# A change to a kernel

A Trainium2 kernel in Tile. Each change is traced through the code before it is run; then its result is given, and at the end why.

## The inputs

From the reference program:

~~~python
D_MODEL = 1024
BATCH = 1
SEQ = 512
DEPTH = 1
CHUNK = 64
EPS = 1e-6
D_A = D_MODEL
CONV_A = 3
D_B = D_MODEL
LRU_HEADS = 16
LRU_BW = D_B // LRU_HEADS
CONV_B = 4
LRU_C = 8.0
D_C = D_MODEL
RWKV_HEAD = 64
RWKV_HEADS = D_C // RWKV_HEAD
R_W = 64
R_A = 64
R_V = 32
R_G = 128
LNX_EPS = RWKV_HEAD * 1e-5
D_FF = 4 * D_MODEL
N_BRANCH = 3
COLS_A = 3 * D_A
COLS_B = 2 * D_B
COLS_GATE = N_BRANCH * D_MODEL
COLS_C = 3 * D_C + R_W + R_A + R_G
N_IN = COLS_A + COLS_B + COLS_GATE + COLS_C
DEPTH_2 = 2
GRID_W = 64
Q_BLOCK = 128
ROPE_THETA = 10000.0
MLA_HEADS = 8
MLA_Q_LORA = 512
MLA_KV_LORA = 256
MLA_NOPE = 64
MLA_ROPE = 32
MLA_V = 64
GQA_Q_HEADS = 8
GQA_KV_HEADS = 2
GQA_HEAD_DIM = 64
DIFF_HEADS = 8
DIFF_QK = 64
DIFF_V = 2 * DIFF_QK
REL_BUCKETS = 32
REL_MAX_DIST = 128
MOE_GROUPS = 4
MOE_EXPERTS_PER_GROUP = 8
MOE_EXPERTS = MOE_GROUPS * MOE_EXPERTS_PER_GROUP
MOE_TOP_K = 2
MOE_HIDDEN = 512
MOE_BLOCK = 128
AB_IN = sum(AB_SPLITS)
C_OUT = DIFF_HEADS * DIFF_V
def setup_inputs(seed=0):
    out = dict(first_inputs(seed))
    for name, value in second_inputs(seed + 1).items():
        if name != "x":
            out[name + "_2"] = value
    return out
def setup_inputs(seed=0):
    import zlib
    import numpy as np
    out = dict(_drawn_inputs(seed))
    spreads = {}
    factors = {'merge_b': 8.0,
     'lru_conv_b': 5.93,
     'lru_ba': 8.0,
     'lru_bi': 8.0,
     'rwkv_w2': 8.0,
     'rwkv_a0': 3.889,
     'rwkv_a2': 3.914,
     'rwkv_kk': 3.74,
     'rwkv_ka': 3.554,
     'rwkv_lnx_g': 3.142,
     'rwkv_lnx_b': 8.0,
     'norm_mix_2': 8.0,
     'norm_ffn_2': 4.076,
     'ab_q_a_norm_2': 8.0,
     'ab_w_qb_2': 3.135,
     'ab_kv_a_norm_2': 8.0,
     'ab_mla_qn_2': 8.0,
     'ab_mla_kn_2': 8.0,
     'ab_gqa_qn_2': 8.0,
     'ab_gqa_kn_2': 8.0,
     'c_qn_2': 8.0,
     'c_kn_2': 8.0,
     'c_lam_q1_2': 6.641,
     'c_lam_k1_2': 3.791,
     'c_lam_q2_2': 5.016,
     'c_lam_k2_2': 200.0,
     'c_subln_2': 8.0,
     'moe_b_group_2': 5.707,
     'moe_b_expert_2': 7.805}
    for name, (base, spread) in spreads.items():
        noise = np.random.default_rng([zlib.crc32(name.encode()), seed]).standard_normal(out[name].shape)
        drawn = base * np.exp(spread * noise) if base else spread * noise
        out[name] = __import__('jax').numpy.asarray(drawn.astype(out[name].dtype))
    for name, factor in factors.items():
        out[name] = (out[name] * factor).astype(out[name].dtype)
    return out
~~~

## The kernel

This version passes the check below. Parts that the changes do not touch are left out, as marked.

~~~python
import math
from contextlib import ExitStack
import numpy as np
import concourse.bass as bass
import concourse.tile as tile
from concourse import mybir
F32 = mybir.dt.float32
F32R = mybir.dt.float32r
I32 = mybir.dt.int32
AF = mybir.ActivationFunctionType
ALU = mybir.AluOpType
AX = mybir.AxisListType
PSUM = bass.MemoryType.PSUM
DRAM = bass.MemoryType.DRAM
P = 128
# ... lines 16 to 18 left out
L = 32
FIRST_ORDER = [(n[0], int(n[1])) for n in "a0 r0 r1 a1 r2 r3 a2 c0 c1 r4 r5 a3 a4 c2 c3 r6 r7 a5 c4 c5 a6 a7 c6 c7".split()]
NCH = T // L
# ... lines 22 to 35 left out
def lay_out_first(i):
# ... lines 37 to 52 left out
    for j in range(NJ):
        for o in (base, base + D, base + 2 * D, D, 2 * D, 0, 3 * D, 4 * D, 5 * D, 6 * D, 7 * D):
            order.append(np.arange(o + j * P, o + (j + 1) * P))
    win = np.stack([np.ascontiguousarray(w_in[:, o]).reshape(NJ, P, P).transpose(1, 0, 2).reshape(P, D) for o in order])
    bd = []
    for n in ("lru_wa", "lru_wi"):
# ... lines 59 to 63 left out
        bd.append(b)
# ... lines 65 to 74 left out
def shape_constants():
    ident = np.eye(P, dtype=np.float32)
# ... lines 77 to 79 left out
    s, t = np.meshgrid(np.arange(L), np.arange(L), indexing="ij")
    m = np.concatenate([(s < t), (s <= t)], axis=1).astype(np.float32)
    mask = np.tile(m, (4, 1))
    reset = np.zeros((P, NCH, L + 1), np.float32)
    reset[:, :, 0] = 1
    return dict(ident=ident, blk=blk, mask=mask, reset=reset.reshape(P, -1))
class Ctx:
    pass
def split3(nc, hi, lo, full, eng_lo=None):
    nc.scalar.activation(hi, full, AF.Copy)
# ... lines 90 to 111 left out
def weights(nc, K):
    while len(K.got) < 2 and K.plan:
# ... lines 114 to 124 left out
        K.got.append((wh, wl))
# ... lines 126 to 128 left out
def to_channels(nc, K, ps, xn, k):
    pt = ps.tile([P, T], F32, tag="mm", name="pt")
    for b in range(4):
        nc.tensor.transpose(pt[:, b * P:(b + 1) * P], xn[:, b, k * P:(k + 1) * P], K.ident)
    return pt
def channels(nc, K, ps, xn, gain, shift=None):
    for k in range(NJ):
        pt = to_channels(nc, K, ps, xn, k)
        if shift is None:
            nc.scalar.activation(K.hh[:, k], pt, AF.Copy, scale=gain(k))
# ... lines 139 to 144 left out
def first_block(tc, K, d, stage=9, dbg=None):
# ... lines 146 to 149 left out
    pool2 = lambda name, bufs=1, **k: es2.enter_context(tc.tile_pool(name=name, bufs=bufs, **k))
    cst = pool2("cst1")
    ps = pool2("ps1", 3, space=PSUM)
    psx = pool2("psx1", 2, space=PSUM)
# ... lines 154 to 165 left out
    mask = load([P, 2 * L], d["mask"], "mask", eng=nc.scalar)
    reset = load([P, NCH * (L + 1)], d["reset"], "reset", eng=nc.scalar)
    ident = K.ident
# ... lines 169 to 179 left out
    rk = pool2("rk", 4)
# ... lines 181 to 224 left out
    nc.vector.scalar_tensor_tensor(cen, blk, -1.0 / 64, ident, op0=ALU.mult, op1=ALU.add)
# ... lines 226 to 248 left out
    def side(g, wait=0):
        sides.append([g, wait])
    def shift(out, src, mu, om):
        nc.scalar.activation(out, src, AF.Copy, scale=om)
# ... lines 253 to 255 left out
    shift(xwa, o, mul[:, 0:1], oml[:, 0:1])
    nc.scalar.activation(xwa[:64], xwa[:64], AF.Tanh)
    xg = cst.tile([P, T], F32, name="xg")
    o = dense(1, "xg")
    shift(xg, o, mul[:, 1:2], oml[:, 1:2])
    nc.scalar.activation(xg, xg, AF.Tanh, scale=0.5)
    nc.vector.tensor_scalar(xg, xg, 0.5, 0.5, op0=ALU.mult, op1=ALU.add)
    NB = 2
    vz = [cst.tile([P, NCH, NB, 64], F32, name=f"vz{i}") for i in range(2)]
    psr = psc.tile([P, 2, NB, 64], F32, name="psr")
    nc.vector.memset(psr, 0.0)
    mt = {}
    m_t = {}
    def wtile(name, n=T):
        return tp.tile([P, n], F32, tag="t", name=name, bufs=K.nt)
    def wpart(src, name):
        t = tp.tile([P, src.shape[-1]], F32, tag="wj" + name, name=name)
        nc.scalar.dma_start(t, src)
        return t
    def head_sums(sq, w, c, op):
        a = psx.tile([P, 4, 2], F32, tag="x", name="hsum")
        for b in range(4):
            nc.tensor.matmul(a[:, b], sq[:, b * P:(b + 1) * P], w, start=True, stop=True)
        r = K.small.tile([P, 4, 2], F32, tag="hr", name="hr")
        nc.vector.tensor_scalar(r, a, c, None, op0=op)
        nc.gpsimd.tensor_tensor(r, r, K.mhalf.unsqueeze(1).to_broadcast([P, 4, 2]), op=ALU.pow)
        nc.vector.tensor_copy(sq.rearrange("p (c l) -> p c l", l=64),
                              r.rearrange("p b h -> p (b h)").unsqueeze(2).to_broadcast([P, 8, 64]))
        return sq
    def head_turn(rb):
        o = psx.tile([P, T], F32, tag="x", name="hrb")
        for b in range(4):
            nc.tensor.transpose(o[:, b * P:(b + 1) * P], rb[:, b * P:(b + 1) * P], ident)
        return o
    def rkv(j, st):
        jj = j % NB
        i0 = 2 + 11 * j
        t_ = {}
        def mixed(n, q):
            o = dense(i0 + q, n)
            t_[n] = wtile(n + "s")
            shift(t_[n], o, V("mu_" + n, j), DV("ommu_" + n, j))
        z = psx.tile([P, T], F32, tag="x", name="z")
        w2a2 = wpart(d["w2a2"][:, j * P:(j + 1) * P], "w2a2")
        nc.tensor.matmul(z, w2a2[:64], xwa[:64], start=True, stop=True)
        th = wtile("th")
        nc.scalar.activation(th, z, AF.Tanh, scale=0.5, bias=DV("hrwkv_w0", j))
        az = psx.tile([P, T], F32, tag="x", name="az")
        nc.tensor.matmul(az, w2a2[64:], xwa[64:], start=True, stop=True, tile_position=(64, 0))
        ta = wtile("ta")
        nc.scalar.activation(ta, az, AF.Tanh, scale=0.5, bias=DV("hrwkv_a0", j))
        mixed("k", 1)
        ks = t_["k"]
        sq = wtile("sq")
        nc.scalar.activation(sq, ks, AF.Square, scale=V("rwkv_kk", j))
        wc = rk.tile([P, NCH, L + 1], F32, tag="wc", name="wc", bufs=1)
        wi = rk.tile([P, NCH, L + 1], F32, tag="wi", name="wi", bufs=1)
        f2 = lambda t: t.rearrange("p c l -> p (c l)")
        y3 = th.rearrange("p (c l) -> p c l", l=L)
        q = wc[:, :, 1:]
        nc.gpsimd.memset(wc[:, :, 0:1], 0.0)
        nc.gpsimd.tensor_scalar(th, th, -0.5 * EC, -0.5 * EC, op0=ALU.mult, op1=ALU.add)
        nc.vector.scalar_tensor_tensor(q, y3, EXPC[4] / EXPC[5], y3, op0=ALU.add, op1=ALU.mult)
        for n in (3, 2, 1, 0):
            nc.vector.scalar_tensor_tensor(q, q, EXPC[n] / EXPC[5], y3, op0=ALU.add, op1=ALU.mult)
        nc.vector.tensor_scalar(q, q, EXPC[5], 1.0, op0=ALU.mult, op1=ALU.add)
        mixed("r", 0)
        rs = t_["r"]
        rb = head_sums(sq, blk2, 1e-24, ALU.max)
        nc.vector.tensor_tensor_scan(f2(wc), f2(wc), reset, 0.0, op0=ALU.mult, op1=ALU.add)
        nc.vector.reciprocal(wi, wc)
        nc.gpsimd.tensor_copy(st["wl"][:, jj], wc[:, :, L:L + 1].rearrange("p c l -> p (c l)"))
        kp = wtile("kp")
        nc.gpsimd.tensor_scalar(kp, ta, DV("hrwkv_ka", j), DV("1rwkv_ka", j), op0=ALU.mult, op1=ALU.add)
        nc.vector.tensor_tensor(kp, kp, ks, op=ALU.mult)
        nc.gpsimd.tensor_scalar(ta, ta, 0.5, 0.5, op0=ALU.mult, op1=ALU.add)
        mixed("v", 2)
        vs = t_["v"]
        def rest():
            rn = head_turn(rb)
# ... lines 336 to 345 stand in the diff
            nc.vector.scalar_tensor_tensor(kp, kp, V("rwkv_rk", j), rs, op0=ALU.mult, op1=ALU.mult)
            yield 4
            bo = psx.tile([P, T], F32, tag="x", name="bo")
            nc.tensor.matmul(bo, blk, kp, start=True, stop=True)
            bv = rk.tile([P, T], F32, tag="bv", name="bv")
            nc.vector.tensor_tensor(bv, bo, vs, op=ALU.mult)
            MT = rk.tile([P, NCH, 2 * L], F32, tag="MT", name="MT")
            BK = rk.tile([P, NCH, 64], F32, tag="BK", name="BK")
            for hb in range(2):
                if hb:
                    yield
                pm = psx.tile([P, 8, 2 * L], F32, tag="x", name="pm")
                for c8 in range(8):
                    if c8 == 4:
                        yield
                    c = hb * 8 + c8
# ... lines 362 to 368 stand in the diff
                q = slice(64 * h, 64 * h + L)
                nc.sync.dma_start(st["ad"][jj, h].rearrange("c s t -> s c t"), MT[q, :, 0:L])
            yield
            for hb in range(2):
                if hb:
                    yield
                pb = psx.tile([P, 8, 64], F32, tag="x", name="pb")
                for c8 in range(8):
                    if c8 == 4:
                        yield
                    c = hb * 8 + c8
                    for h in range(2):
                        q = slice(64 * h, 64 * h + 64)
                        nc.tensor.matmul(pb[q, c8], bk[q, c].rearrange("p a l -> p (a l)"), ident[q, q], start=True, stop=True,
                                         tile_position=(64 * h, 64 * h))
                nc.scalar.activation(BK[:, hb * 8:hb * 8 + 8], pb, AF.Copy)
            yield
            for hb in range(2):
                if hb:
                    yield
                pb = psx.tile([P, 8, 64], F32, tag="x", name="pvt")
                for c8 in range(8):
                    if c8 == 4:
                        yield
                    c = hb * 8 + c8
                    for h in range(2):
                        q = slice(64 * h, 64 * h + 64)
                        o = slice(64 * h + 32, 64 * h + 64)
                        nc.tensor.matmul(pb[o, c8], vs[q, c * L:(c + 1) * L], cen[q, q], start=True, stop=True,
                                         tile_position=(64 * h, 64 * h + 32))
                for h in range(2):
# ... lines 400 to 432 stand in the diff
            st["BK"].append(BK)
            st["bv"].append(bv)
        def then():
            yield from rest()
            if jj == NB - 1:
                side(batch(j // NB))
        side(then())
    def solve(st):
        n = NB * 2 * NCH
        at = tp.tile([n, L, L], F32, tag="at", name="at", bufs=1)
        xt = tp.tile([n, L, L], F32, tag="xt", name="xt", bufs=1)
        tm = tp.tile([n, L * L // 4 + 16], F32, tag="tm", name="tm", bufs=1)
        nc.sync.dma_start(at, st["ad"].rearrange("j h c s t -> (j h c) s t"))
        nc.gpsimd.memset(xt, 0.0)
        nc.gpsimd.memset(xt.rearrange("p s t -> p (s t)")[:, 0:L * L:L + 1], 1.0)
        for t in range(L - 1, 0, -1):
            w = L - t
            m = tm[:, :t * w].rearrange("p (s c) -> p s c", c=w)
            nc.vector.tensor_tensor(m, at[:, 0:t, t:t + 1].to_broadcast([n, t, w]),
                                    xt[:, t:t + 1, t:].to_broadcast([n, t, w]), op=ALU.mult)
# ... lines 453 to 494 stand in the diff
        ys = [psx.tile([P, T], F32, tag="y", name="y") for _ in range(NB)]
        heads = [(jj, h, slice(64 * h, 64 * h + 64)) for jj in range(NB) for h in range(2)]
        for c in range(NCH):
            uv = Vz[:, c]
            if c:
                for jj, h, q in heads:
                    nc.tensor.matmul(psr[64 * h:64 * h + 32, 0, jj], st["MT"][jj][q, c, 0:L], u0[q, jj], start=True, stop=True,
                                     tile_position=(64 * h, 64 * h))
                uv = tp.tile([P, NB, 64], F32, tag="uv", name="uv")
                nc.vector.tensor_tensor(uv, psr[:, 0], Vz[:, c], op=ALU.add)
            if c < NCH - 1:
                for jj, h, q in heads:
                    nc.tensor.matmul(psr[q, 1, jj], st["BK"][jj][q, c], uv[q, jj], start=True, stop=True,
                                     tile_position=(64 * h, 64 * h))
                un = tp.tile([P, NB, 64], F32, tag="un", name="un")
                wl = st["wl"][:, :, c:c + 1].to_broadcast([P, NB, 64])
                if c:
                    nc.vector.tensor_tensor(un, psr[:, 1], u0, op=ALU.add)
                    nc.vector.tensor_tensor(un, un, wl, op=ALU.mult)
                else:
                    nc.vector.tensor_tensor(un, psr[:, 1], wl, op=ALU.mult)
# ... lines 516 to 522 stand in the diff
    gc, m_d = {}, set()
    def rwkv_out(j, st, y):
        ysb = wtile("ysb")
        nc.scalar.activation(ysb, y, AF.Copy)
        sq = wtile("sq")
        nc.scalar.activation(sq, ysb, AF.Square)
        yield 2
        rb = head_sums(sq, blk2m, 64 * 1e-5, ALU.add)
        yield 4
        rn = head_turn(rb)
        nc.vector.tensor_tensor(ysb, ysb, rn, op=ALU.mult)
        nc.gpsimd.tensor_scalar(ysb, ysb, V("rwkv_lnx_g", j), V("rwkv_lnx_b", j), op0=ALU.mult, op1=ALU.add)
        nc.gpsimd.tensor_tensor(ysb, ysb, st["bv"][j % NB], op=ALU.add)
        gg = psx.tile([P, T], F32, tag="x", name="gg")
        nc.tensor.matmul(gg, wpart(d["g2"][:, j * P:(j + 1) * P], "g2"), xg, start=True, stop=True)
        nc.vector.tensor_tensor(ysb, ysb, gg, op=ALU.mult)
        yield
        while j not in m_d:
            yield
        m_ = reload_m(j)
        while j not in gc:
            yield
        nc.vector.scalar_tensor_tensor(ysb, gc.pop(j), 1.0, ysb, op0=ALU.add, op1=ALU.mult)
        nc.gpsimd.tensor_tensor(m_, m_, ysb, op=ALU.add)
        m_t[j] = m_
        if j < NJ - 2:
            nc.sync.dma_start(dm[j], m_)
    dm = K.dram.tile([NJ, P, T], F32, name="dm")
    def reload_m(j):
        m_ = wtile("m")
        nc.sync.dma_start(m_, dm[j])
        return m_
    def gate(o, j, n):
        t = wtile("gt" + n)
        nc.scalar.activation(t, o, AF.Tanh, scale=0.5, bias=DV("hmerge_b" + n, j))
        return t
    def lru(j, u, r_):
        lru_w = tp.tile([P, 2, P], F32, tag="lruw", name="lruw")
        nc.scalar.dma_start(lru_w, d["lru_w"][:, :, j])
        ga = psx.tile([P, T], F32, tag="x", name="ga")
        nc.tensor.matmul(ga, lru_w[:, 0], u, start=True, stop=True)
        tg = wtile("tg")
        nc.scalar.activation(tg, ga, AF.Tanh, scale=0.5, bias=DV("hlru_ba", j))
        gi = psx.tile([P, T], F32, tag="x", name="gi")
        nc.tensor.matmul(gi, lru_w[:, 1], u, start=True, stop=True)
        ti = wtile("ti")
        nc.scalar.activation(ti, gi, AF.Tanh, scale=0.5, bias=DV("hlru_bi", j))
        nc.vector.scalar_tensor_tensor(u, ti, 1.0, u, op0=ALU.add, op1=ALU.mult)
        aa = wtile("aa")
        nc.scalar.activation(aa, tg, AF.Exp, scale=sp4n[:, j:j + 1], bias=sp4n[:, j:j + 1])
        for _ in range(3):
            nc.scalar.activation(aa, aa, AF.Square)
        nc.scalar.activation(tg, tg, AF.Tanh, scale=sp4[:, j:j + 1], bias=sp4[:, j:j + 1])
        nc.scalar.activation(ti, aa, AF.Square)
        nc.vector.scalar_tensor_tensor(tg, ti, 1.0, tg, op0=ALU.add, op1=ALU.mult)
        nc.scalar.activation(tg, tg, AF.Sqrt, scale=0.0625)
        nc.vector.memset(tg[:, 0:1], 0.25)
        nc.gpsimd.tensor_tensor(u, u, tg, op=ALU.mult)
        hb = r_["hb"] = wtile("hb")
        nc.vector.tensor_tensor_scan(hb, aa, u, 0.0, op0=ALU.mult, op1=ALU.add)
        yield
    def abg(j):
        i0 = 2 + 11 * j + 3
        o = dense(i0, "c")
        cs = wtile("cs")
        nc.scalar.activation(cs, o, AF.Copy)
        o = dense(i0 + 1, "x")
        cx = wtile("cx", T + 2)
        nc.gpsimd.memset(cx[:, 0:2], 0.0)
        nc.vector.tensor_tensor(cx[:, 2:], cs, o, op=ALU.mult)
        ya = wtile("ya")
        nc.gpsimd.tensor_scalar(ya, cx[:, 2:], V("ca2", j), 0.0, op0=ALU.mult, op1=ALU.add)
        nc.vector.scalar_tensor_tensor(ya, cx[:, 0:T], V("ca0", j), ya, op0=ALU.mult, op1=ALU.add)
        nc.vector.scalar_tensor_tensor(ya, cx[:, 1:T + 1], V("ca1", j), ya, op0=ALU.mult, op1=ALU.add)
        o = dense(i0 + 2, "b")
        nc.vector.tensor_tensor(ya, ya, o, op=ALU.mult)
        o = dense(i0 + 3, "xb")
        xb = wtile("xb", T + 3)
        nc.gpsimd.memset(xb[:, 0:3], 0.0)
        nc.scalar.activation(xb[:, 3:], o, AF.Copy)
        u = wtile("u")
        nc.gpsimd.tensor_scalar(u, xb[:, 3:], V("cb3", j), V("lru_conv_b", j), op0=ALU.mult, op1=ALU.add)
        for t in range(3):
            nc.vector.scalar_tensor_tensor(u, xb[:, t:t + T], V(f"cb{t}", j), u, op0=ALU.mult, op1=ALU.add)
        r_ = {}
        side(lru(j, u, r_), 3)
        o = dense(i0 + 4, "gb")
        g2_ = wtile("gb2")
        nc.scalar.activation(g2_, o, AF.Square)
        nc.gpsimd.tensor_scalar(g2_, g2_, math.sqrt(2 / math.pi) * 0.044715, math.sqrt(2 / math.pi), op0=ALU.mult, op1=ALU.add)
        nc.vector.tensor_tensor(g2_, g2_, o, op=ALU.mult)
        nc.scalar.activation(g2_, g2_, AF.Tanh)
        nc.vector.scalar_tensor_tensor(g2_, g2_, 1.0, o, op0=ALU.add, op1=ALU.mult)
        hb = r_["hb"]
        nc.gpsimd.tensor_tensor(hb, hb, g2_, op=ALU.mult)
        t = gate(dense(i0 + 5, "ga"), j, "a")
        m_ = wtile("m")
        nc.vector.scalar_tensor_tensor(m_, t, 1.0, ya, op0=ALU.add, op1=ALU.mult)
        if dbg and "qa" in dbg:
            nc.sync.dma_start(dbg["qa"][j], m_)
        t = gate(dense(i0 + 6, "gb"), j, "b")
        nc.vector.scalar_tensor_tensor(hb, t, 1.0, hb, op0=ALU.add, op1=ALU.mult)
        if dbg and "qb" in dbg:
            nc.sync.dma_start(dbg["qb"][j], hb)
        nc.gpsimd.tensor_tensor(m_, m_, hb, op=ALU.add)
        nc.sync.dma_start(dm[j], m_)
        m_d.add(j)
    def new_state(b):
# ... lines 631 to 637 stand in the diff
        solve(st)
        yield 24
        yield from apply_solved(st)
        yield
        ys = chain(st)
        yield 28
        for j in range(NB):
            side(rwkv_out(NB * b + j, st, ys[j]))
            yield 4
    for kind, j in FIRST_ORDER:
        if kind == "r":
            if j % NB == 0:
                sts[j // NB] = new_state(j // NB)
            rkv(j, sts[j // NB])
        elif kind == "a":
            abg(j)
        else:
            gc[j] = gate(dense(2 + 11 * j + 10, "gc"), j, "c")
        if (kind, j) == ("a", 1) and "c_oh" in d:
            bias_rows(tc, K, d, wtile, psx)
    while sides:
        step()
    for j in range(NJ - 2):
        m_t[j] = reload_m(j)
    if stage == 1:
        for j in range(NJ):
            nc.sync.dma_start(dbg["m"][j], m_t[j])
    for j in range(NJ):
        nc.scalar.activation(hh[:, j], m_t[j], AF.Copy, scale=0.5)
        nc.vector.scalar_tensor_tensor(hl[:, j], m_t[j], 0.5, hh[:, j].bitcast(F32), op0=ALU.mult, op1=ALU.subtract)
    es2.close()
    x = K.x = K.es.enter_context(tc.tile_pool(name="xp", bufs=1, reuse_waits="tile")).tile([P, 4, D], F32, name="x")
    K.tmp = K.es.enter_context(tc.tile_pool(name="tmp", bufs=2, reuse_waits="tile"))
    K.es_gm = ExitStack()
    gm = K.es_gm.enter_context(tc.tile_pool(name="gm", bufs=1, reuse_waits="tile"))
    pool3 = lambda name, bufs=1, **k: es.enter_context(tc.tile_pool(name=name, bufs=bufs, reuse_waits="tile", **k))
    tp = pool3("tp2", 3)
    xnp = pool3("xnp2")
    gp = pool3("gp2", 2)
    ps = pool3("ps2", 4, space=PSUM)
    psa = pool3("psa2", 4, space=PSUM)
    for b in range(4):
        nc.sync.dma_start(x[:, b], xr[:, b])
    g2n = xnp.tile([P, NJ], F32, name="g2n")
    nc.scalar.dma_start(g2n, d["pv"][:, VI["norm2_g"] * NJ:(VI["norm2_g"] + 1) * NJ])
    fg = xnp.tile([P, D], F32, name="fg")
    nc.scalar.dma_start(fg, d["final_g"].unsqueeze(0).to_broadcast([P, D]))
    xn = xnp.tile([P, 4, D], F32, name="xn")
    side = ada(tc, K, d, tp, ps) if "ada_w" in d else iter(())
    n_tick = [0]
    def tick():
        n_tick[0] += 1
        for _ in range(1 + n_tick[0] % 2):
            next(side, None)
    def plan_rows(w, n, first_row=0):
        for half in range(2):
            plan(K, w[first_row:first_row + n // 2, half])
    def rows_product(w, n, lhs, first_row=0, accs=(psa, psa), done=None):
        for half in range(2):
            acc = [accs[half].tile([P, T], F32, tag="acc" if accs[half] is psa else "mm", name="acc") for _ in range(4)]
            for i in range(n // 2):
                wh, wl = weights(nc, K)
                tick()
                for b in range(4):
                    t = slice(b * P, (b + 1) * P)
                    for q in range(2):
                        ah, al = lhs(2 * i + q)
                        c = slice(q * T, (q + 1) * T)
                        s0, s1 = i == 0 and q == 0, i == n // 2 - 1 and q == 1
                        nc.tensor.matmul(acc[b], ah[:, t], wh[:, c], start=s0, stop=False)
                        nc.tensor.matmul(acc[b], ah[:, t], wl[:, c], start=False, stop=False)
                        nc.tensor.matmul(acc[b], al[:, t], wh[:, c], start=False, stop=s1)
            for b in range(4):
                xs = x[:, b, half * T:(half + 1) * T]
                nc.vector.tensor_tensor(xs, xs, acc[b], op=ALU.add)
                if done:
                    done(b, half)
    ss = sums(K, "x")
    def scaled(b, half):
        row_squares(nc, K, ss, x, b, half)
# ... lines 718 to 731 left out
    def up(g):
        gh = gp.tile([P, G, T], F32R, tag="gh", name="gh")
        gl = gp.tile([P, G, T], F32R, tag="gl", name="gl")
        for q in range(G):
# ... lines 736 to 738 left out
            for k in range(NJ):
                c = slice(k * P, (k + 1) * P)
# ... lines 741 to 747 left out
    def final(b, half):
        c = slice(half * T, (half + 1) * T)
# ... lines 750 to 752 left out
        if half:
# ... lines 754 to 756 left out
            K.r1.append(r1)
# ... lines 758 to 762 left out
    for g in range(4):
        nxt = up(g + 1) if g < 3 else None
        if g == 3:
            for _ in side:
# ... lines 767 to 784 left out
def second_constants():
    t = np.arange(T)
    mc, ms = _rope(t, 32)
    rc, rs = _rope(t // 64, 32)
    cc, cs = _rope(t % 64, 32)
    return dict(rope_m=np.ascontiguousarray(np.stack([_tok(mc), _tok(ms)], 1)),
                rope_g=np.ascontiguousarray(np.stack([_tok(np.stack([rc, cc], 1)), _tok(np.stack([rs, cs], 1))], 1)))
# ... lines 792 to 800 left out
    one = np.ones(32, np.float32)
# ... lines 802 to 819 left out
def ada(tc, K, d, tp, ps):
# ... lines 821 to 833 left out
    for l in range(2):
        mod = K.cg.tile([P, 6, NJ], F32, name=f"mod{l}")
        for q in range(6):
            acc = tp.tile([P, D], F32, tag="adac", name="adac", bufs=2)
            for k in range(NJ):
                yield
# ... lines 840 to 849 left out
        K.mod.append(mod)
# ... lines 851 to 855 left out
def row_half(nc, K, o, out, col, h):
    for k in range(4):
        nc.tensor.matmul(o[:, k * P:(k + 1) * P], col[:, 4 * h + k:4 * h + k + 1].to_broadcast([P, P]), K.ident, start=True, stop=True)
    nc.scalar.activation(out[:, h * T:(h + 1) * T], o, AF.Copy)
# ... lines 860 to 891 left out
def tok_product(nc, K, psa, n, kper, nk, lhs):
    acc = [psa.tile([P, T], F32, tag="acc", name="acc")[:, :n] for _ in range(4)]
    for i in range(nk // kper):
        wh, wl = weights(nc, K)
        for b in range(4):
            t = slice(b * P, (b + 1) * P)
            for q in range(kper):
                k = i * kper + q
                ah, al = lhs(k)
                c = slice(q * n, (q + 1) * n)
# ... lines 902 to 908 left out
def residual(nc, K, psa, x, lhs, ss, between):
    for half in range(2):
        c = slice(half * T, (half + 1) * T)
# ... lines 912 to 917 left out
def scores(nc, S, qT, kT, rows, t):
    kw = dict(tile_position=(rows.start, 0)) if rows.stop - rows.start <= 64 else {}
# ... lines 920 to 922 left out
def pipeline(n, stages):
    last = max(lag for lag, _ in stages)
# ... lines 925 to 928 left out
def attention_ab(tc, K, d, dbg=None):
# ... lines 930 to 949 left out
    for b, a in enumerate(tok_product(nc, K, psa, 512, 2, NJ, hlhs)):
        nc.scalar.activation(gq[:, b, 0:8].rearrange("p h e -> p (h e)"), a, AF.Copy)
    for b, a in enumerate(tok_product(nc, K, psa, 256, 4, NJ, hlhs)):
        nc.scalar.activation(gq[:, b, 8:12].rearrange("p (h q) e -> p h q e", q=2),
                             a[:, :128].rearrange("p (h e) -> p h e", e=64).unsqueeze(2).to_broadcast([P, 2, 2, 64]), AF.Copy)
        nc.scalar.activation(vg[:, b].rearrange("p h e -> p (h e)"), a[:, 128:], AF.Copy)
# ... lines 956 to 984 left out
    st = qk.tile([P, 2, 4], F32, name="st")
    sr = qk.tile([P, 2, 4], F32, name="sr")
    for b, a in enumerate(tok_product(nc, K, psa, 512, 2, NJ, hlhs)):
        nc.scalar.activation(cq[:, b], a, AF.Copy)
        nc.scalar.activation(K.junk, cq[:, b], AF.Square, accum_out=st[:, 0, b:b + 1])
    for b, a in enumerate(tok_product(nc, K, psa, 288, 2, NJ, hlhs)):
        nc.scalar.activation(ckv[:, b], a, AF.Copy)
# ... lines 992 to 997 left out
    for k in range(6):
        src = cq[:, :, k * P:(k + 1) * P] if k < 4 else ckv[:, :, (k - 4) * P:(k - 3) * P]
        pt = ps.tile([P, T], F32, tag="mm", name="pt")
        for b in range(4):
            nc.tensor.transpose(pt[:, b * P:(b + 1) * P], src[:, b], K.ident)
        nc.scalar.activation(cth[:, k], pt, AF.Copy, scale=lng[:, k:k + 1])
# ... lines 1004 to 1011 left out
    for i in range(2):
        for b, a in enumerate(tok_product(nc, K, psa, 384, 2, 4, clhs)):
            nc.scalar.activation(mq[:, b, 4 * i:4 * i + 4].rearrange("p h e -> p (h e)"), a, AF.Copy, scale=sr[:, 0, b:b + 1])
    for i in range(2):
        for b, a in enumerate(tok_product(nc, K, psa, 512, 2, 2, vlhs)):
            a4 = a.rearrange("p (h e) -> p h e", e=128)
            nc.scalar.activation(mq[:, b, 8 + 4 * i:12 + 4 * i, 0:64], a4[:, :, :64], AF.Copy, scale=sr[:, 1, b:b + 1])
            nc.scalar.activation(va[:, b, 4 * i:4 * i + 4], a4[:, :, 64:], AF.Copy, scale=sr[:, 1, b:b + 1])
# ... lines 1020 to 1029 left out
    def heads_T(src, n, tag, scale):
        pt = pst.tile([P, T], F32, tag="t", name="ht")
        for b in range(4):
            nc.tensor.transpose(pt[:n, b * P:(b + 1) * P], src[:, b], K.ident)
        h = qt.tile([P, T], F32R, tag=tag + "h", name=tag + "h")
        lo = qt.tile([P, T], F32R, tag=tag + "l", name=tag + "l")
        nc.scalar.activation(h[:n], pt[:n], AF.Copy, scale=scale)
# ... lines 1037 to 1064 left out
    def soft(n):
        u, b = n // 4, n % 4
        S = pss.tile([P, T], F32, tag="S", name="S")
        scores(nc, S, qTs[u], kTs[u], slice(64 * (u % 2), 64 * (u % 2) + 64) if u < 8 else slice(0, 96), slice(b * P, (b + 1) * P))
# ... lines 1069 to 1075 left out
    def turn(n):
# ... lines 1077 to 1079 left out
        pt = pst.tile([P, 4, P], F32, tag="t", name="prT")
        for k in range(4):
            nc.tensor.transpose(pt[:, k], prs[n][:, k * P:(k + 1) * P], K.ident)
        if b % 2:
            nc.scalar.activation(PTs[u][:, :, b * P:(b + 1) * P], pt, AF.Copy)
        else:
            nc.vector.tensor_copy(PTs[u][:, :, b * P:(b + 1) * P], pt)
    def values(n):
# ... lines 1088 to 1091 left out
        for k in range(4):
            for i in range(2):
                v = vg[:, k, j // 2] if j < 4 else va[:, k, 2 * (j - 4) + i]
                nc.tensor.matmul(o[64 * i:64 * i + 64], v, PTs[2 * j + i][:, k], start=k == 0, stop=k == 3, tile_position=(0, 64 * i))
        j = (j + 4) % 8
        nc.scalar.activation(K.hh[:, j], o, AF.Copy)
# ... lines 1098 to 1127 left out
def lay_out_moe(i):
# ... lines 1129 to 1131 left out
    for l in range(2):
        w = np.concatenate([g("moe_w_group")[l], g("moe_w_expert")[l].transpose(1, 0, 2).reshape(D, NE)], 1)
        w = np.concatenate([w, np.zeros((D, 28), w.dtype)], 1)
        wr.append(w.reshape(NJ, P, 64).transpose(1, 0, 2))
        br.append(np.concatenate([g("moe_b_group")[l], g("moe_b_expert")[l].reshape(NE)]))
# ... lines 1137 to 1149 left out
def router_weights(nc, K, l, psa):
# ... lines 1151 to 1161 left out
    V.tensor_tensor(sel, K.ident[:, 0:36], K.ident[:, 64:100], op=ALU.add)
    K.router = gain, shift, wr, sel
def moe(tc, K, d, l, dbg=None):
# ... lines 1165 to 1187 left out
    pl = pu.tile([P, T], F32, tag="u0", name="pl")
    for k in range(NJ):
        pt = px.tile([P, T], F32, tag="x", name="pt")
        for b in range(4):
            nc.tensor.transpose(pt[:, b * P:(b + 1) * P], x[:, b, k * P:(k + 1) * P], K.ident)
        hT = t1.tile([P, T], F32, tag="hT", name="hT", bufs=3)
        if k % 2:
            S_.activation(hT, pt, AF.Copy)
        else:
            V.tensor_copy(hT, pt)
        z = slice(64 * (k % 2), 64 * (k % 2) + 64)
        nc.tensor.matmul(pl[z], wg[:, k], hT, start=k < 2, stop=k >= NJ - 2, tile_position=(0, z.start))
    lt = t1.tile([P, T], F32, name="lt")
    S_.activation(lt, pl, AF.Copy)
# ... lines 1202 to 1205 left out
    for b in range(4):
        for h in range(2):
            c = slice(h * T, (h + 1) * T)
# ... lines 1209 to 1260 left out
    def gather(g):
# ... lines 1262 to 1271 left out
        for k2 in range(4):
            o = px.tile([P, 2, 256], F32, tag="x", name="xg")
            for i in range(2):
                c = slice((2 * k2 + i) * P, (2 * k2 + i + 1) * P)
# ... lines 1276 to 1299 left out
    def turn(n, src, q, dst):
        o = px.tile([P, T], F32, tag="c", name="rowt")
        for b in range(4):
            nc.tensor.matmul(o[:, b * P:(b + 1) * P], src[:, q, b:b + 1].to_broadcast([P, P]), K.ident, start=True, stop=True)
        if n % 2:
            S_.activation(dst, o, AF.Copy)
# ... lines 1306 to 1350 left out
    def pair(q, xe):
# ... lines 1352 to 1357 left out
        ys = [wk.tile([P, T], F32, tag="y", name="y") for _ in range(2)]
# ... lines 1359 to 1368 left out
        for i in range(4):
            ws = [load_e(d["moe_w_up"][l, e], i) for e in es2]
            for kk in range(2):
                k = 2 * i + kk
                for h in range(2):
                    for z in range(2):
                        s = slice(64 * z, 64 * z + 64)
                        nc.tensor.matmul(o[h][s], xe[:, k, c0 + 64 * z:c0 + 64 * z + 64], ws[z][:, kk, h * T:(h + 1) * T],
                                         start=k == 0, stop=k == NJ - 1, tile_position=(0, 64 * z))
        S_.activation(sl, o[0], AF.Silu)
        V.scalar_tensor_tensor(sl, o[1], gs1[:, 0:1], sl, op0=ALU.mult, op1=ALU.mult)
        pt = px.tile([P, 4, P], F32, tag="x", name="aT")
        for k in range(4):
            nc.tensor.transpose(pt[:, k], sl[:, k * P:(k + 1) * P], K.ident)
        S_.activation(aT, pt, AF.Copy)
        o = [pd.tile([P, T], F32, tag=f"d{h}", name=f"d{h}") for h in range(2)]
        for i in range(2):
            ws = [load_e(d["moe_w_down"][l, e], i) for e in es2]
            for kk in range(2):
                k = 2 * i + kk
                for h in range(2):
                    for z in range(2):
                        s = slice(64 * z, 64 * z + 64)
                        nc.tensor.matmul(o[h][s], aT[:, k, s], ws[z][:, kk, h * T:(h + 1) * T],
                                         start=k == 0, stop=k == 3, tile_position=(0, 64 * z))
# ... lines 1394 to 1398 left out
    def combine(GT, yh, yl):
        for h in range(2):
            for b in range(4):
# ... lines 1402 to 1405 left out
                c = slice(h * T, (h + 1) * T)
# ... lines 1407 to 1422 left out
def gather_more(nc, K, og, iota, hhv, hlv, modulate, xo, new_gm, new_tmp, new_xr, new_ps):
# ... lines 1424 to 1429 left out
    for h in range(2):
# ... lines 1431 to 1435 left out
        S_.activation(xr, o[:64], AF.Copy)
        o = new_ps().rearrange("p (c e) -> p c e", e=P)[:, :, :64]
        for c in range(4):
            nc.tensor.transpose(o[:, c], xr[:, c * P:(c + 1) * P], K.ident[:64, :64])
        for c in range(4):
            modulate(V if h else S_, xo[:, 4 * h + c], o[:, c], 4 * h + c)
def overflow(tc, K, d, l, k_):
# ... lines 1443 to 1459 left out
    with tc.For_i(0, nb, 1) as it:
        with tc.tile_pool(name=f"ow{l}", bufs=6, reuse_waits="tile") as ow, \
# ... lines 1462 to 1480 left out
            for i in range(4):
                w = load_e(d["moe_w_up"], i)
                for kk in range(2):
                    k = 2 * i + kk
                    for a in range(2):
                        for z in range(2):
                            nc.tensor.matmul(u[a][64 * z:64 * z + 64], xe[:, k], w[:, kk, a * T + z * 256:a * T + z * 256 + 256],
                                             start=k == 0, stop=k == NJ - 1, tile_position=(0, 64 * z))
# ... lines 1489 to 1492 left out
            for c in range(2):
                nc.tensor.transpose(pt[:, c], sl[:, c * P:(c + 1) * P], K.ident)
            aT = wk.tile([P, 2, P], F32, name="aT")
            S_.activation(aT, pt, AF.Copy)
            y = pq.tile([P, T], F32, tag="y", name="y")
            for i in range(2):
                w = load_e(d["moe_w_down"], i)
                for kk in range(2):
                    for z in range(2):
                        nc.tensor.matmul(y[64 * z:64 * z + 64], aT[:, kk, 64 * i:64 * i + 64], w[:, kk, z * T:(z + 1) * T],
                                         start=i == 0 and kk == 0, stop=i == 1 and kk == 1, tile_position=(0, 64 * z))
# ... lines 1504 to 1506 left out
            for h in range(2):
                q = slice(64 * h, 64 * h + 64)
                V.tensor_tensor(ys[q], y[q], g2b[q, h * T:(h + 1) * T], op=ALU.mult)
            split3(nc, yh, yl, ys)
            for b in range(4):
                for h in range(2):
                    q = slice(64 * h, 64 * h + 64)
                    o = ps.tile([P, T], F32, tag="c", name="cb", bufs=3)
                    t = GT[q, b * P:(b + 1) * P]
                    nc.tensor.matmul(o, t, yh[q], start=True, stop=False, tile_position=(64 * h, 0))
                    nc.tensor.matmul(o, t, yl[q], start=False, stop=True, tile_position=(64 * h, 0))
                    c = slice(h * T, (h + 1) * T)
# ... lines 1519 to 1548 left out
def bias_rows(tc, K, d, wtile, ps):
# ... lines 1550 to 1554 left out
    for h in range(2):
        c = slice(h * T, (h + 1) * T)
# ... lines 1557 to 1559 left out
        nc.tensor.matmul(o[:8], rb[:32, :8], oh[:32], start=True, stop=True, tile_position=(0, 0))
# ... lines 1561 to 1580 left out
def mixer_c(tc, K, d, dbg=None):
# ... lines 1582 to 1611 left out
    for gi in range(2):
        for wi, nm in ((0 + gi, "q"), (2 + gi, "k"), (4 + gi, "v")):
            t = qk.tile([P, 4, 512], F32, name=f"c{nm}{gi}")
            for b, a in enumerate(tok_product(nc, K, psa, T, 2, NJ, hlhs)):
                if b % 2 or nm != "v":
                    S_.activation(t[:, b], a, AF.Copy)
# ... lines 1618 to 1627 left out
                later.append((t[:, b].rearrange("p (h e) -> p h e", e=64), rr))
# ... lines 1629 to 1640 left out
    def heads_T(src, tag, g):
        pt = pst.tile([P, T], F32, tag="t", name="ht")
        for b in range(4):
            nc.tensor.transpose(pt[:, b * P:(b + 1) * P], src[:, b], K.ident)
        h = qt.tile([P, T], F32R, tag=tag + "h", name=tag + "h")
        lo = qt.tile([P, T], F32R, tag=tag + "l", name=tag + "l")
        S_.activation(h, pt, AF.Copy, scale=g)
        V.scalar_tensor_tensor(lo, pt, g, h.bitcast(F32), op0=ALU.mult, op1=ALU.subtract)
        return h, lo
    st = {}
    def prepare(h):
        gi = h // 4
        e = slice(h % 4 * 128, h % 4 * 128 + 128)
# ... lines 1654 to 1661 left out
        c.rs = K.small.tile([P, 4, 2], F32, tag="rs", name="rs", bufs=3)
# ... lines 1663 to 1668 left out
    def soft(n):
        c, b = st[n // 4], n % 4
        t = slice(b * P, (b + 1) * P)
        pr = []
        sm = K.small.tile([P, 2], F32, tag="sm", name="sm", bufs=4)
        for s in range(2):
            S = pss.tile([P, T], F32, tag="S", name="S")
            scores(nc, S, c.qT, c.kT, slice(64 * s, 64 * s + 64), t)
# ... lines 1677 to 1681 left out
            pr.append(p)
        V.reciprocal(c.rs[:, b], sm)
        rho = K.small.tile([P, 1], F32, tag="rho", name="rho", bufs=4)
        V.scalar_tensor_tensor(rho, c.rs[:, b, 1:2], sm[:, 0:1], nlam, op0=ALU.mult, op1=ALU.mult)
        c.A[b] = pp.tile([P, T], F32, tag="A", name="A", bufs=3)
        V.scalar_tensor_tensor(c.A[b], pr[1], rho, pr[0], op0=ALU.mult, op1=ALU.add)
    def turn(n):
# ... lines 1689 to 1691 left out
        pt = pst.tile([P, 4, P], F32, tag="t", name="prT")
        for k in range(4):
            nc.tensor.transpose(pt[:, k], c.A[b][:, k * P:(k + 1) * P], K.ident)
        S_.activation(c.PT[:, :, b * P:(b + 1) * P], pt, AF.Copy)
    def values(n):
# ... lines 1697 to 1705 left out
        c.on = tp.tile([P, 4, P], F32, tag="on", name="on")
        S_.activation(c.on, o, AF.Copy)
        for b in range(4):
            S_.activation(sq[:, b * P:(b + 1) * P], c.on[:, b], AF.Square, scale=c.rs[:, b, 0:1], accum_out=ss[:, b:b + 1])
        rr = K.small.tile([P, 4], F32, tag="orr", name="orr")
        pow_rows(nc, K, ss, 128, 1e-6, rr)
        V.tensor_tensor(rr, rr, c.rs[:, :, 0], op=ALU.mult)
        G_.tensor_tensor(c.on, c.on, rr.unsqueeze(2).to_broadcast([P, 4, P]), op=ALU.mult)
    def finish(n):
# ... lines 1715 to 1717 left out
        pt = pst.tile([P, T], F32, tag="t", name="oT")
        for b in range(4):
            nc.tensor.transpose(pt[:, b * P:(b + 1) * P], st[h].on[:, b], K.ident)
        S_.activation(K.hh[:, h], pt, AF.Copy, scale=sub)
# ... lines 1722 to 1733 left out
def program(tc, d, out):
    nc = tc.nc
    with ExitStack() as es:
# ... lines 1737 to 1743 left out
        K.ident = cg.tile([P, P], F32, name="ident")
        nc.scalar.dma_start(K.ident, d["ident"])
# ... lines 1746 to 1773 left out
~~~

## The check

Each version is built for the chip and then run in the instruction-level simulator with its race detector on. The run must end, and the outputs must be finite and agree with the reference within bounds. A version can fail by a data race, a semaphore race, a deadlock, NaN or inf, wrong values, a read of memory that it has not written, or a refusal by the build. The simulator fills memory that was never written with NaN and refuses most reads of bytes that still belong to an earlier tile. Tile gives a tile its slot at its first write; tiles of one tag take their slots in the order in which the code first writes them, while other ready work may be reordered; a deadlock over slots is found when the kernel is built.

## Change 1, to the kernel above

~~~diff
--- before.py
+++ after.py
@@ -336,10 +336,10 @@
             kk = ks
             nc.vector.scalar_tensor_tensor(kk, ks, V("rwkv_kk", j), rn, op0=ALU.mult, op1=ALU.mult)
             c3 = lambda t: t.rearrange("p (c l) -> p c l", l=L)
-            ar = rk.tile([P, NCH, 2, L], F32, tag="ar", name="ar")
+            ar = rk.tile([P, 2, NCH, L], F32, tag="ar", name="ar")
             bk = rk.tile([P, NCH, 2, L], F32, tag="bk", name="bk", bufs=1)
-            nc.vector.scalar_tensor_tensor(ar[:, :, 0], c3(kk), -1.0, wc[:, :, 0:L], op0=ALU.mult, op1=ALU.mult)
-            nc.gpsimd.tensor_tensor(ar[:, :, 1], c3(rs), wc[:, :, 1:], op=ALU.mult)
+            nc.vector.scalar_tensor_tensor(ar[:, 0], c3(kk), -1.0, wc[:, :, 0:L], op0=ALU.mult, op1=ALU.mult)
+            nc.gpsimd.tensor_tensor(ar[:, 1], c3(rs), wc[:, :, 1:], op=ALU.mult)
             nc.vector.tensor_tensor(kk, kk, ta, op=ALU.mult)
             nc.vector.tensor_tensor(bk[:, :, 0], c3(kk), wi[:, :, 1:], op=ALU.mult)
             nc.gpsimd.tensor_tensor(bk[:, :, 1], c3(kp), wi[:, :, 1:], op=ALU.mult)
@@ -362,7 +362,7 @@
                     for h in range(2):
                         q = slice(64 * h, 64 * h + 64)
                         nc.tensor.matmul(pm[q, c8], bk[q, c].rearrange("p a l -> p (a l)"),
-                                         ar[q, c].rearrange("p a l -> p (a l)"), start=True, stop=True,
+                                         ar[q, :, c], start=True, stop=True,
                                          tile_position=(64 * h, 64 * h))
                 nc.vector.tensor_tensor(MT[:, hb * 8:hb * 8 + 8], pm, mask.unsqueeze(1).to_broadcast([P, 8, 2 * L]), op=ALU.mult)
             for h in range(2):
@@ -400,33 +400,26 @@
                     o = slice(64 * h + 32, 64 * h + 64)
                     nc.scalar.activation(st["vz"][o, hb * 8:hb * 8 + 8, jj], pb[o], AF.Copy)
             yield
-            AM = rk.tile([P, NCH // 2, 64], F32, tag="AM", name="AM", bufs=2)
-            pb = psx.tile([P, 8, 64], F32, tag="x", name="pam")
-            for c in range(NCH):
-                if c and c % 4 == 0:
-                    yield
-                for h in range(2):
-                    q = slice(64 * h, 64 * h + 64)
-                    o = slice(64 * h + 32 * (c % 2), 64 * h + 32 * (c % 2) + 32)
-                    nc.tensor.matmul(pb[o, c // 2], ar[q, c, 0], ident[q, q], start=True, stop=True, tile_position=(64 * h, o.start))
+            AM = rk.tile([P, 4, P], F32, tag="AM", name="AM", bufs=2)
+            pb = psx.tile([P, 4, P], F32, tag="x", name="pam")
+            for g in range(4):
+                nc.tensor.transpose(pb[:, g], ar[:, 0, 4 * g:4 * g + 4].rearrange("p c l -> p (c l)"), ident)
             nc.scalar.activation(AM, pb, AF.Copy)
             yield
-            for hb in range(2):
-                if hb:
+            MV = rk.tile([P, 2, 4, 64], F32, tag="MV", name="MV", bufs=2)
+            pb = [psx.tile([P, 4, 64], F32, tag="x", name="pmv") for _ in range(2)]
+            for g in range(4):
+                if g == 2:
                     yield
-                pb = psx.tile([P, 8, 64], F32, tag="x", name="pmv")
-                for c8 in range(8):
-                    if c8 == 4:
-                        yield
-                    c = hb * 8 + c8
+                for c4 in range(4):
+                    c = 4 * g + c4
                     for h in range(2):
-                        o = slice(64 * h, 64 * h + 32)
                         o2 = slice(64 * h + 32, 64 * h + 64)
-                        nc.tensor.matmul(pb[o, c8], MT[o2, c, 0:L], st["vz"][o2, c, jj], start=True, stop=True,
-                                         tile_position=(64 * h + 32, 64 * h))
-                for h in range(2):
-                    o = slice(64 * h, 64 * h + 32)
-                    nc.scalar.activation(st["vz"][o, hb * 8:hb * 8 + 8, jj], pb[o], AF.Copy)
+                        nc.tensor.matmul(pb[h][32 * c4:32 * c4 + 32, g], MT[o2, c, 0:L], st["vz"][o2, c, jj], start=True, stop=True,
+                                         tile_position=(64 * h + 32, 32 * c4))
+            nc.scalar.activation(MV[:, 0], pb[0], AF.Copy)
+            nc.vector.tensor_copy(MV[:, 1], pb[1])
+            st["MV"].append(MV)
             st["AM"].append(AM)
             st["ar"].append(ar)
             st["MT"].append(MT)
@@ -453,42 +446,42 @@
             nc.vector.tensor_tensor(xt[:, 0:t, t:], xt[:, 0:t, t:], m, op=ALU.add)
         nc.sync.dma_start(st["td"].rearrange("j h c s t -> (j h c) s t"), xt)
         for jj in range(NB):
-            TT = rk.tile([P, NCH, L], F32, tag="TT", name="TT", bufs=2)
+            TT = rk.tile([P, 2, 4, L], F32, tag="TT", name="TT", bufs=2)
             for h in range(2):
-                for i in range(2):
-                    nc.sync.dma_start(TT[64 * h + L * i:64 * h + L * i + L], st["td"][jj, h].rearrange("c s t -> s c t"))
+                nc.sync.dma_start(TT[:, h], st["td"][jj, h].rearrange("(g c) s t -> (c s) g t", c=4))
             st["TT"].append(TT)
     def apply_solved(st):
         for jj in range(NB):
             if jj:
                 yield
-            TT = st["TT"][jj]
-            AM, MT = st["AM"][jj], st["MT"][jj]
+            TT, AM, MV, MT = (st[n][jj] for n in ("TT", "AM", "MV", "MT"))
             pt = [psx.tile([P, NCH // 2, L], F32, tag="x", name="pta") for _ in range(2)]
-            for c in range(NCH):
-                if c and c % 4 == 0:
+            for c4 in range(4):
+                if c4 == 2:
                     yield
-                for h in range(2):
-                    q = slice(64 * h, 64 * h + 64)
-                    o = slice(64 * h + 32 * (c % 2), 64 * h + 32 * (c % 2) + 32)
-                    nc.tensor.matmul(pt[c % 2][q, c // 2], AM[o, c // 2], TT[o, c], start=True, stop=True, tile_position=(o.start, 64 * h))
+                r = slice(32 * c4, 32 * c4 + 32)
+                for g in range(4):
+                    for h in range(2):
+                        q = slice(64 * h, 64 * h + 64)
+                        nc.tensor.matmul(pt[c4 % 2][q, 2 * g + c4 // 2], AM[r, g, q], TT[r, h, g], start=True, stop=True,
+                                         tile_position=(32 * c4, 64 * h))
             for i in range(2):
                 nc.vector.tensor_copy(MT[:, i:NCH:2, 0:L], pt[i])
             yield
-            for hb in range(2):
-                if hb:
+            pt = [psx.tile([P, NCH // 2, 64], F32, tag="x", name="ptm") for _ in range(2)]
+            for c4 in range(4):
+                if c4 == 2:
                     yield
-                pt = psx.tile([P, 8, 64], F32, tag="x", name="ptm")
-                for c8 in range(8):
-                    if c8 == 4:
-                        yield
-                    c = hb * 8 + c8
+                r = slice(32 * c4, 32 * c4 + 32)
+                for g in range(4):
                     for h in range(2):
                         o = slice(64 * h, 64 * h + 32)
-                        nc.tensor.matmul(pt[o, c8], TT[o, c], st["vz"][o, c, jj], start=True, stop=True, tile_position=(64 * h, 64 * h))
+                        nc.tensor.matmul(pt[c4 % 2][o, 2 * g + c4 // 2], TT[r, h, g], MV[r, h, g], start=True, stop=True,
+                                         tile_position=(32 * c4, 64 * h))
+            for i in range(2):
                 for h in range(2):
                     o = slice(64 * h, 64 * h + 32)
-                    nc.scalar.activation(st["vz"][o, hb * 8:hb * 8 + 8, jj], pt[o], AF.Copy)
+                    nc.scalar.activation(st["vz"][o, i:NCH:2, jj], pt[i][o], AF.Copy)
     def chain(st):
         Vz = st["vz"]
         u0 = None
@@ -516,7 +509,7 @@
             for jj, h, q in heads:
                 oo = ys[jj][q, c * L:(c + 1) * L]
                 if c:
-                    nc.tensor.matmul(oo, u0[q, jj], st["ar"][jj][q, c, 1], start=True, stop=False, tile_position=(64 * h, 64 * h))
+                    nc.tensor.matmul(oo, u0[q, jj], st["ar"][jj][q, 1, c], start=True, stop=False, tile_position=(64 * h, 64 * h))
                 nc.tensor.matmul(oo, uv[q, jj], st["MT"][jj][q, c, L:], start=c == 0, stop=True, tile_position=(64 * h, 64 * h))
             u0 = un
         return ys
@@ -631,7 +624,7 @@
         return dict(wl=rk.tile([P, NB, NCH], F32, tag="wl", name="wl", bufs=2), vz=vz[b % 2],
                     ad=drp.tile([NB, 2, NCH, L, L], F32, tag="ad", name="ad"),
                     td=drp.tile([NB, 2, NCH, L, L], F32, tag="td", name="td"),
-                    ar=[], MT=[], BK=[], bv=[], AM=[], TT=[])
+                    ar=[], MT=[], BK=[], bv=[], AM=[], TT=[], MV=[])
     sts = {}
     def batch(b):
         st = sts[b]
~~~

### Trace

1. The hunks, in order.
- Hunk 1: `ar` goes from `[P, NCH, 2, L]` to `[P, 2, NCH, L]`; its two writers become `ar[:, 0]`, `ar[:, 1]`.
- Hunk 2: the moving operand of the `pm` matmul becomes `ar[q, :, c]`.
- Hunk 3: `AM` becomes `[P, 4, P]`, filled by four transposes into `pam` (`psx`, tag "x"). A new SBUF tile `MV` (`rk`, bufs=2) is filled from two `pmv` tiles, tag "x".
- Hunk 4: `TT` becomes `[P, 2, 4, L]`, loaded through a new rearrange of `td`. `apply_solved` loops over row tiles `c4` into `pta` and `ptm`, two tiles each, tag "x".
- Hunk 5: `chain` reads `ar[q, 1, c]`.
- Hunk 6: the state gains `MV=[]`.

2. Constants and the `ar` layout. `psx` tiles `[P, T]` fill one bank, so T = 512 and NCH = 16. `ar[:, 0]` is `[P, 16, 32]`, matching `c3(kk)` and `wc[:, :, 0:L]`. `ar[q, :, c]` is `[64, 2, 32]` with steps 512 and 1, inside a row of 1024 elements. Its order is a then l, as `(a l)` gave. The output `pm[q, c8]` is `[64, 64]`, one free dim against two; the Trainium skill does not say whether the builder wants equal dims. `ar[q, 1, c]` is the `rs * wc` half for chunk c, as before. Values unchanged.

3. `AM`. For g = 0 the input is chunks 0..3, 128 contiguous columns; for g = 3 chunks 12..15. So `AM[32*c4 + l, g, ch]` holds `ar[ch, 0, 4g + c4, l]`. All four transposes use the full array and write 4 × 512 B = one bank; each overwrites its own columns. `AM` is fully written by the copy and is still 2 KiB a partition.

4. `MV`. Matmul: lhsT `MT[o2, c, 0:L]` (32×32), rhs `vz[o2, c, jj]` (32×64), row tile 32 or 96, column tile `32*c4`, equal to the output's start partition. `pb[h]` receives only row tile `64h + 32`, so each bank sees one row tile. c4 = 0..3 and g = 0..3 cover 128 partitions × 256 columns before both copies. `vz[o2]` is written by the kept `pvt` copy just above. `MV[32*c4 + t, h, g]` is chunk 4g + c4 of head h. ScalarE reads `pb[0]`, VectorE reads `pb[1]`: different banks.

5. `TT` load. Does `"(g c) s t -> (c s) g t"` form a legal pattern? In `td[jj, h]` the chunk step is 1024 and the s step 32; 32 × 32 = 1024, so `(c s)` merges into 128 rows of step 32, and g steps 4096. `TT[32*c4 + s, h, g, t]` is `td[4g + c4, s, t]`. Tile orders the load after the `td` store. It agrees with the rows of `AM` and `MV`.

6. Indices in `apply_solved`. Chunk c = 4g + c4 goes to `pt[c4 % 2]`, slot `2g + c4 // 2`. The copy puts slot k of `pt[i]` in chunk i + 2k. g = 0, c4 = 0: chunk 0. g = 1, c4 = 3: slot 3 of `pt[1]`, chunk 7 = 4 + 3. g = 3, c4 = 2: slot 7 of `pt[0]`, chunk 14. The same map serves `vz[o, i:NCH:2, jj]`. `ptm` is written and read on partitions `o` only. Rows `vz[o]`, no longer written in `rest`, are written here for all 16 chunks before `chain` reads `Vz[:, c]`.

7. Row tiles against banks, `pta`. The Trainium skill, PSUM — Partial Sum Buffer, states that two TensorE writes from different row tiles of one tiling mode into one bank and quadrant collide, and that software must keep them apart. The Trainium skill, TensorE: Matmul & The Clock Gate, states that matmuls start and end in order yet overlap across row tiles.
- Before: `pt[0]` partitions 0–63 came only from row tile 0, partitions 64–127 only from row tile 64; `pt[1]` from 32 and 96 likewise. One row tile per bank and quadrant.
- After: c4 = 0 writes `pt[0]`, both halves `q`, from row tile 0 (8 matmuls). c4 = 1 writes `pt[1]` from row tile 32. c4 = 2 writes `pt[0]`, the same quadrants, slots 1, 3, 5, 7, from row tile 64. c4 = 3 writes `pt[1]` from row tile 96.
- What separates row tile 0 from row tile 64 in `pt[0]`? Eight matmuls of row tile 32, a third tile that can itself overlap, and a `yield`, which only lets other code be traced. Both groups read the same `AM` and `TT`, so no input wait falls between them. Tile gives two TensorE instructions queue order only, which does not suffice across row tiles.
- No printed line puts a semaphore between the c4 = 0 and c4 = 2 writes: a bank conflict, first reached in batch 0, jj = 0.

8. `ptm`. Before, partitions 0–31 came from row tile 0 and 64–95 from row tile 64. After, `pt[0][o]` for h = 0 and 1 is written from row tile 0 (c4 = 0) and row tile 64 (c4 = 2), `pt[1][o]` from 32 and 96. The same unordered pair recurs. A doubt remains: with eight matmuls between the groups and completion in order, the real overlap may be nil, and a detector may count that as ordered.

9. Slots of tag "x", two in `psx`. `pmv` now holds both slots over a `yield`, and `ptm` does too; `pta` did already. If another side's "x" tile is first written during that yield, it takes its turn after both `pmv` tiles and needs one released. The release needs the g = 2, 3 matmuls, whose inputs `MT` and `vz[o2]` are ready and need no new slot. Ready work may be reordered, so the cycle does not close from the printed lines. `step` is left out.

10. `MV` slots. Two tiles per batch, bufs=2, freed by the `ptm` matmuls of `apply_solved`. The next batch's `MV` write needs that release, and holds `pb[0]`, `pb[1]` until it comes, while `ptm` needs "x" slots. In `FIRST_ORDER`, r2 and r3 follow closely on r1, and `batch` has `yield 24` before `apply_solved`. Could `pmv` of batch 1 be first written before `pta` of batch 0? `AM` has the same lifetime with bufs=2 and is copied from `pam` just before, so a `pam` would already hold one slot and block `pta`'s pair in the passing order. `MV` is freed slightly later than `AM`, at `ptm`. A `pmv` of the next batch traced between `pta` and `ptm` of jj = 0 would close a cycle; the trace order depends on the unseen `step`, so this is possible, not shown.

11. Space. `MV` adds 2 × 2048 B; `TT` shrinks from 2048 to 1024 B, saving 2 × 1024 B. Net +2 KiB a partition; the total cannot be formed.

12. Weighing. Indices, coverage and operands agree with the old version, so values should be right. A slot deadlock (step 10) or a refusal over space (step 11) would come at build but rests on unseen lines, and a refusal as in step 2 rests on a rule that the Trainium skill does not state. The cross-row-tile writes into one bank and quadrant (steps 7, 8) stand in the printed code on every schedule, with nothing but queue order between them. The forecast is a PSUM bank conflict reported at the c4 = 2 matmuls into `pta`, with a pass as the main alternative.

Verdict before the run: it fails with a data race (chance of passing: 36 in 100).

### Result

The version failed with a data race.

~~~text
PsumBankConflict: PSUM bank conflict (core 0): PE WRITE(pta_1832) and the earlier PE WRITE(pta_1832) both use PSUM bank 4, partitions 0-31, and nothing orders them: the earlier instruction is PE instruction #991 and engine PE is only synchronized with PE instructions through #980. PSUM collision: two Tensor Engine matmuls from different row tiles (stationary operands at SBUF partitions 0 and 64, tiling mode 32x64) write the same PSUM bank quadrant (partitions 0-63 and 0-63) without ordering. The PE array runs different row tiles of one tiling mode concurrently; on trn2 this is NRT error 1004 (PSUM_COLLISION) at 4 or more fp32 columns per matmul and silently wrong sums at 1-2 columns.
Prior Instruction I-1840 :  PE Matmult out=[dt.float32@pta_1832_set+192:[[256, 64], [1, 32]]] in=[dt.float32@TT_1533_set+96:[[256, 32], [1, 32]], dt.float32@AM_1107_set+384:[[512, 32], [1, 64]]] start_tensor_calc=True stop_tensor_calc=True tile_size=(32, 64) tile_position=(0, 0) 
Current Instruction I-1878 :  PE Matmult out=[dt.float32@pta_1832_set+32:[[256, 64], [1, 32]]] in=[dt.float32@TT_1533_set+16384:[[256, 32], [1, 32]], dt.float32@AM_1107_set+32768:[[512, 32], [1, 64]]] start_tensor_calc=True stop_tensor_calc=True tile_size=(32, 64) tile_position=(64, 0) 
~~~

## Trying a fix

Step 7 found this fault. The earlier matmul I-1840 has `tile_position=(0, 0)`, the current I-1878 has `(64, 0)`; both write `pta_1832` in bank 4, and PE is synchronized only through #980, short of #991. Step 8's `ptm` has the same slip. Each row tile needs a bank of its own until it is copied out.

~~~diff
--- before.py
+++ after.py
@@ -456,31 +456,29 @@
                 yield
             TT, AM, MV, MT = (st[n][jj] for n in ("TT", "AM", "MV", "MT"))
-            pt = [psx.tile([P, NCH // 2, L], F32, tag="x", name="pta") for _ in range(2)]
             for c4 in range(4):
                 if c4 == 2:
                     yield
+                pt = psx.tile([P, 4, L], F32, tag="x", name="pta")
                 r = slice(32 * c4, 32 * c4 + 32)
                 for g in range(4):
                     for h in range(2):
                         q = slice(64 * h, 64 * h + 64)
-                        nc.tensor.matmul(pt[c4 % 2][q, 2 * g + c4 // 2], AM[r, g, q], TT[r, h, g], start=True, stop=True,
+                        nc.tensor.matmul(pt[q, g], AM[r, g, q], TT[r, h, g], start=True, stop=True,
                                          tile_position=(32 * c4, 64 * h))
-            for i in range(2):
-                nc.vector.tensor_copy(MT[:, i:NCH:2, 0:L], pt[i])
+                nc.vector.tensor_copy(MT[:, c4:NCH:4, 0:L], pt)
             yield
-            pt = [psx.tile([P, NCH // 2, 64], F32, tag="x", name="ptm") for _ in range(2)]
             for c4 in range(4):
                 if c4 == 2:
                     yield
+                pt = psx.tile([P, 4, 64], F32, tag="x", name="ptm")
                 r = slice(32 * c4, 32 * c4 + 32)
                 for g in range(4):
                     for h in range(2):
                         o = slice(64 * h, 64 * h + 32)
-                        nc.tensor.matmul(pt[c4 % 2][o, 2 * g + c4 // 2], TT[r, h, g], MV[r, h, g], start=True, stop=True,
+                        nc.tensor.matmul(pt[o, g], TT[r, h, g], MV[r, h, g], start=True, stop=True,
                                          tile_position=(32 * c4, 64 * h))
-            for i in range(2):
                 for h in range(2):
                     o = slice(64 * h, 64 * h + 32)
-                    nc.scalar.activation(st["vz"][o, i:NCH:2, jj], pt[i][o], AF.Copy)
+                    nc.scalar.activation(st["vz"][o, c4:NCH:4, jj], pt[o], AF.Copy)
     def chain(st):
         Vz = st["vz"]
~~~

Every `pta` and `ptm` tile now sees one row tile. A later tile in the same slot waits for the copy that read the former one, and that copy waited for its matmuls, so the row tiles are ordered. Slot g goes to chunk 4g + c4, all 16 covered. No tile is held over a `yield`, but tiles created after it could queue behind a `pmv` pair and deadlock through `MV`; unchanged yields make that unlikely. Chance of passing: 85 in 100.

The patched version passed the check.

The pass confirms that the reported conflict is gone, that indices and coverage hold, and that no slot deadlock arises; the patched version was not run on a chip. The patch cures the fault in `pta` and, by the code, in `ptm`, whose hunks no run tested alone. It gives up overlap of c4 = 0 with 2 and of 1 with 3, and doubles the copies out of both. `MV` and the new layouts stay. The sentence before the patch that each row tile needs a bank of its own is stricter than the rule: row tiles may share a bank in different quadrants, as row tiles 0 and 64 did before the change, and in one quadrant if a wait orders them.

## Why change 1 failed

The rule comes from the message and agrees with the Trainium skill, PSUM — Partial Sum Buffer: matmuls from different row tiles of one tiling mode must not write one bank quadrant without ordering, even at different columns. Before the change each quadrant of `pta` and `ptm` had a single row tile, which protected these lines. By the message, with 32 columns per matmul an overlap on a chip raises error 1004 (not run).

The trace in hindsight. Step 7 decided it, and its pair is the one reported. The first result settles step 8's doubt about the detector: eight intervening matmuls did not count as ordering. How far the two groups would overlap on a chip was not measured. In the failing version the build already went through, which closes the doubts there on `ar[q, :, c]` (step 2), slot deadlock (steps 9, 10) and space (step 11); the pass closes them for the patched version. Steps 9, 10 and 11 rested on left-out lines, and step 7's "first reached in batch 0, jj = 0" is not confirmed by the message. The second fault, `ptm` in step 8, was not reported; the patched version no longer has it.

To carry over. When a change moves matmuls to new `tile_position` rows, list for each PSUM tile and quadrant the row tiles that write it. More than one of the same tiling mode in a quadrant needs separate tiles, or a wait or an explicit drain that orders them, since queue order and intervening matmuls do not.
